# A change to a kernel

A Trainium2 kernel in Tile for eight cores. Each change is traced through the code before it is run; then its result is given, and at the end why.

## The inputs

From the reference program:

~~~python
D_MODEL = 1024
BATCH = 1
SEQ = 256
DEPTH = 2
CHUNK = 64
D_MIX = D_MODEL
D_POOL = D_MIX // 2
POOL_WINDOWS = (2, 4, 8, 16)
N_POOL_GROUPS = len(POOL_WINDOWS)
POOL_GROUP = D_POOL // N_POOL_GROUPS
D_MLSTM = D_MIX - D_POOL
N_MLSTM_HEADS = 4
MLSTM_HEAD_DIM = D_MLSTM // N_MLSTM_HEADS
CONV_WIDTH = 4
D_IN = D_POOL + 4 * D_MLSTM + 2 * N_MLSTM_HEADS
D_FF_DENSE = ((8 * D_MODEL // 3 + 127) // 128) * 128
N_EXPERTS = 8
TOP_K = 2
D_FF_EXPERT = 7 * D_MODEL // 2
N_DENSE_LAYERS = (DEPTH + 1) // 2
N_MOE_LAYERS = DEPTH // 2
ALPHA = (2 * DEPTH) ** 0.25
BETA = (8 * DEPTH) ** -0.25
LN_EPS = 1e-5
kernel_name = "hybrid_pool_mlstm_moe_deepnorm"
~~~

The reference program's inputs, by name, type and shape, before any split over the cores:

~~~text
x: bfloat16 [1, 256, 1024]
w_in: bfloat16 [2, 1024, 2568]
b_gates: bfloat16 [2, 8]
conv_w: bfloat16 [2, 4, 1024]
conv_b: bfloat16 [2, 1024]
pool_w: bfloat16 [2, 4, 128, 128]
pool_scale: bfloat16 [2, 512]
mlstm_g: bfloat16 [2, 512]
w_out: bfloat16 [2, 1024, 1024]
ln1_g: bfloat16 [2, 1024]
ln1_b: bfloat16 [2, 1024]
ln2_g: bfloat16 [2, 1024]
ln2_b: bfloat16 [2, 1024]
wg_dense: bfloat16 [1, 1024, 2816]
wu_dense: bfloat16 [1, 1024, 2816]
wd_dense: bfloat16 [1, 2816, 1024]
w_router: bfloat16 [1, 1024, 8]
b_router: bfloat16 [1, 8]
wg_exp: bfloat16 [1, 8, 1024, 3584]
wu_exp: bfloat16 [1, 8, 1024, 3584]
wd_exp: bfloat16 [1, 8, 3584, 1024]
~~~

## The kernel

This version passes the check below. Parts that the changes do not touch are left out, as marked.

~~~python
from concourse import mybir
import concourse.bass as bass
AF = mybir.ActivationFunctionType
ALU = mybir.AluOpType
AX = mybir.AxisListType
bf = mybir.dt.bfloat16
f32 = mybir.dt.float32
i32 = mybir.dt.int32
M8 = ("core_a", "core_b", "hbm")
ALPHA = 4.0 ** 0.25
EPS = 1e-5
LNEXP = "natural_log_exp_and_others"
GROUPS = [list(range(8))]
PUMPS = (0, 2, 8, 1, 11, 0, 3)
def input_shard_spec():
    return {
        "w_out": (None, None, M8),
        "wg_dense": (None, None, M8),
        "wu_dense": (None, None, M8),
        "wd_dense": (None, M8, None),
        "wg_exp": (None, None, None, "hbm"),
        "wu_exp": (None, None, None, "hbm"),
        "wd_exp": (None, None, "hbm", None),
    }
def kernel(tc, ins, outs):
    nc = tc.nc
    out = outs[0]
    V, S, G, T, SP = nc.vector, nc.scalar, nc.gpsimd, nc.tensor, nc.sync
    pid = nc.partition_id()
    hh = pid // 2
    pp = pid % 2
    NOSYNC = mybir.DependencyInfo(mybir.DependencyClass.NoSync, mybir.DependencyReason.DATA)
    SYNC = mybir.DependencyInfo(mybir.DependencyClass.Sync, mybir.DependencyReason.DATA)
    import contextlib
    es = contextlib.ExitStack()
    with es:
        cp = es.enter_context(tc.sbuf_pool(name="const", bufs=1))
        wp = es.enter_context(tc.sbuf_pool(name="wts", bufs=1))
        ap_ = es.enter_context(tc.sbuf_pool(name="act", bufs=1))
        tp = es.enter_context(tc.sbuf_pool(name="tmp", bufs=1))
        def ctile(shape, dt, name):
            return cp.tile(shape, dt, name=name)
        def act4(shape, dt, name):
            return ap_.tile(shape, dt, name=name, tag="act4", bufs=5)
        def tmp(shape, dt, name, tag=None, bufs=1):
            return tp.tile(shape, dt, name=name, tag=tag or name, bufs=bufs)
        queue, later, gates, sizes = [], [], [], []
        def load(dst, src, kb=256):
            i = SP.dma_start(out=dst, in_=src)
            depth = 6 if len(queue) < 9 else (3 if kb <= 256 else 2)
            if len(queue) >= depth:
                tc.add_manual_dep(i.ins, queue[-depth].ins.name, SYNC, reason="throttle")
            for g in gates:
                tc.add_manual_dep(i.ins, g.ins.name, SYNC, reason="exchange first")
            gates.clear()
            queue.append(i)
            return i
        def pump(n, gate=None):
            for _ in range(min(n, len(later))):
                load(*later.pop(0)())
            if gate is not None:
                gates.append(gate)
        x = ins["x"]
        xtok = act4([128, 2, 1024], bf, "xtok")
        for b in range(2):
            load(xtok[:, b], x[0, b * 128:(b + 1) * 128, :])
        gw = ctile([128, 2, 8, 8], bf, "gw")
        def load_gw(l):
            load(gw[:, l], ins["w_in"][l].rearrange("(k p) f -> p k f", p=128)[:, :, 2560:2568])
        load_gw(0)
        E0 = wp.tile([128, 8, 512], bf, name="E0", tag="s0")
        E1 = wp.tile([128, 8, 512], bf, name="E1", tag="s1")
        E2 = wp.tile([128, 4, 8, 128], bf, name="E2", tag="e2")
        def win(l, col):
            return ins["w_in"][l].rearrange("(k p) f -> p k f", p=128)[:, :, bass.ds(hh * 128 + col, 128)]
        def load_win(l, E):
            load(E[:, :, 0:128], win(l, 512))
            load(E[:, :, 128:256], win(l, 1024))
            load(E[:, :, 256:384], win(l, 1536))
            load(E2[:, l], win(l, 0))
            load(E[:, :, 384:512], win(l, 2048))
        load_win(0, E0)
        def load_wout(l):
            load(E2[:, 2 + l], ins["w_out"][l].rearrange("(k p) f -> p k f", p=128))
        load_wout(0)
        parC = ctile([96, 128], bf, "parC")
        parL = ctile([64, 128], bf, "parL")
        bgraw = ctile([128, 16], bf, "bgraw")
        pw = ctile([128, 2, 128], bf, "pw")
        S.dma_start(out=parC[0:64], in_=ins["conv_w"][:, :, :].rearrange("l j (c p) -> (l j c) p", p=128))
        S.dma_start(out=parC[64:80], in_=ins["conv_b"][:, :].rearrange("l (c p) -> (l c) p", p=128))
        S.dma_start(out=parC[80:88], in_=ins["pool_scale"][:, :].rearrange("l (c p) -> (l c) p", p=128))
        S.dma_start(out=parC[88:96], in_=ins["mlstm_g"][:, :].rearrange("l (c p) -> (l c) p", p=128))
        S.dma_start(out=bgraw[:], in_=ins["b_gates"][:, :].flatten().partition_broadcast(128))
        es.enter_context(tc.manual_schedule(engines={mybir.EngineType.PE}))
        ps = es.enter_context(contextlib.ExitStack())
        pA = ps.enter_context(tc.psum_pool(name="psA", bufs=1))
        def bank(shape, dt, name):
            return pA.tile(shape, dt, name=name, tag="b", bufs=7)
        def warm(n, t=None):
            if n:
                t = t if t is not None else pA.tile([128, 512], f32, name="wm", tag="f", bufs=1)
                for _ in range(n):
                    T.matmul(t[:], zerob[:, 0:128], zerob[:], start=True, stop=True)
# ... lines 105 to 127 left out
        hgb = ctile([128, 8], f32, "hgb")
        cw = lambda l, j, qk: hsel[:, l * 8 + j * 2 + qk: l * 8 + j * 2 + qk + 1]
        pcol = lambda i, l, k: par[:, i * 16 + l * 8 + k: i * 16 + l * 8 + k + 1]
        def sel_gates(l):
            V.tensor_copy(gsel[:, l].rearrange("p k (t o) -> p k t o", o=1), gw[:, l].rearrange("p k (t c) -> p k t c", c=4)[:, :, :, bass.ds(hh, 1)])
        def make_diag(l):
            for qk in range(2):
                for j in range(4):
                    V.tensor_scalar(diag[:, l, qk, j], identb[:], cw(l, j, qk), None, ALU.mult)
        ET = mybir.EngineType
        with tc.manual_schedule(engines={ET.PE, ET.DVE, ET.Pool}):
# ... lines 139 to 144 left out
            for i, nm in enumerate(("ln1_g", "ln1_b", "ln2_g", "ln2_b")):
                G.dma_start(out=parL[i * 16:(i + 1) * 16], in_=ins[nm][:, :].rearrange("l (c p) -> (l c) p", p=128))
            for l in range(2):
                G.dma_start(out=pw[:, l], in_=ins["pool_w"][l, bass.ds(hh, 1)].rearrange("o c d -> (o c) d"))
# ... lines 149 to 186 left out
        V.tensor_tensor(out=band[:], in0=bt[:], in1=xd[:], op=ALU.subtract)
        def seq_mm(items):
            n = len(items)
            for i, (o, l, r, st) in enumerate(items):
                T.matmul(o, l, r, start=st, stop=i == n - 1, skip_group_check=True)
        stc = ctile([128, 2, 2, 33], bf, "stc")
        G.memset(stc[:], 0.0)
        def exchange(rs, rb, nm, cc, sems, dst, S4):
            rq = tmp([128, 256], bf, "rq" + nm, "rqb")
            S.activation(rq[:], rb[:], AF.Square)
# ... lines 197 to 204 left out
            cc.remote_dma_broadcast_einops(S4[:], s4[:], remote_sem=sems[1], repeat="R p t -> S p R t")
            cc.wait_inc(sems[0], 16, acquire=[dst[:]])
            cc.wait_inc(sems[1], 16, acquire=[S4[:]])
        def open_block(outs_, n):
            blk = contextlib.ExitStack()
            cc = blk.enter_context(tc.collective(replica_groups=GROUPS, shared_outs=[o[:] for o in outs_], sems=n))
            return blk, cc
# ... lines 212 to 237 left out
        def gbcols(i, l, nm):
            t = tmp([128, 8, 33], bf, "gb" + nm, "gb")
            V.memset(t[:], 0.0)
            for z in range(2):
                V.tensor_copy(t[:, :, 32 * z:32 * z + 1], par[:, (i + z) * 16 + l * 8:(i + z) * 16 + l * 8 + 8].rearrange("p (k o) -> p k o", o=1))
            return t
        def fold(W, n, gb, sc, col):
            pf = pA.tile([33, 512], f32, name="pf", tag="f", bufs=1)
            for k in range(8):
                T.matmul(pf[:, 0:n], gb[:, k], W[:, k], start=k == 0, stop=k == 7)
            V.tensor_copy(sc[:, col:col + n], pf[:, 0:n])
        def own_norm(rown, rstd, mr, i, l, nm):
            pmr = bank([128, 256], f32, "pmr" + nm)
            for b in range(2):
                T.matmul(pmr[:, b * 128:(b + 1) * 128], mr[:, b:b + 1].to_broadcast([128, 128]), ident[:], start=b == 0, stop=b == 1, skip_group_check=True)
            h = tmp([128, 256], f32, "hown" + nm, "hown", 1)
            V.tensor_tensor(out=h[:], in0=rown[:], in1=rstd[:], op=ALU.mult)
            V.tensor_tensor(out=h[:], in0=h[:], in1=pmr[:], op=ALU.subtract)
            V.tensor_scalar(h[:], h[:], hgb[:, i * 2 + l: i * 2 + l + 1], hgb[:, (i + 1) * 2 + l:(i + 1) * 2 + l + 1], ALU.mult, ALU.add)
            return h
        def mixer(l, XT, E, ln, fill, mid=None, gap=None, pumps=(0, 0)):
            U = E2[:, l]
# ... lines 260 to 383 left out
            V.tensor_tensor_scan(mrep[:], psR[:], zeros[:], 0.0, ALU.max, ALU.max)
            mown = mrep[:, bass.ds(pp * 128, 128)]
            nm = tmp([128, 2, 128], f32, "nm")
            V.tensor_tensor(out=nm[:], in0=maskp[:], in1=mown.unsqueeze(1).to_broadcast([128, 2, 128]), op=ALU.subtract)
# ... lines 388 to 391 left out
            mrow = tmp([1, 128], f32, "mrow")
            V.tensor_copy(mrow[:], mrep[0:1, bass.ds(pp * 128, 128)])
            T.matmul(psM[:], mrow[:], ones[0:1, 0:1], start=True, stop=True)
            em = tmp([128, 1], f32, "em")
            V.tensor_tensor(out=em[:], in0=psM[:], in1=bcol[:, bass.ds(pp, 1)], op=ALU.add)
            V.tensor_scalar(em[:], em[:], -40.0, None, ALU.max)
            S.activation(em[:], em[:], AF.Exp, scale=-2.0)
            kq = tmp([128, 384], bf, "kq")
            cb = lambda z: hsel[:, 16 + 2 * l + z:17 + 2 * l + z]
            V.scalar_tensor_tensor(kq[:, 0:256], psC[:, 1], cb(1), sg[:, 0:256], ALU.add, ALU.mult)
            V.scalar_tensor_tensor(kq[:, 256:384], psC[:, 0, own], cb(0), sg[:, 256:384], ALU.add, ALU.mult)
            psS = bank([128, 2, 128], f32, "psS")
            for i in range(2):
# ... lines 405 to 419 left out
            V.tensor_scalar(dsq[:], dsq[:], dsq[:, 0:1], em[:, 0:1], ALU.mult, ALU.max)
            V.tensor_scalar(dn[:], dsq[:], EPS, mv[:, 1:2], ALU.mult, ALU.add)
            V.tensor_scalar(dn[:], dn[:], 1e-37, None, ALU.max)
            S.activation(dn[:], dn[:], AF.Ln)
            S.activation(dn[:], dn[:], AF.Exp, scale=-0.5)
            hn = tmp([128, 128], f32, "hnm")
            V.scalar_tensor_tensor(hn[:], psN[:, 0:128], mv[:, 0:1], so[:], ALU.subtract, ALU.mult)
            yb = tmp([128, 128], bf, "yb")
            V.tensor_scalar(yb[:], hn[:], dn[:, 0:1], None, ALU.mult)
            blks.append(opener())
            psY = bank([128, 128], bf, "psY")
            T.transpose(psY[:], yb[:], identb[:])
            ysl = V.tensor_scalar(ys[:, 1], psY[:], hsel[:, 22 + l:23 + l], None, ALU.mult)
            pump(pumps[0], ysl)
# ... lines 434 to 437 left out
            pump(pumps[1])
            fv = fill() if ln is None else fill(rstd, mr_)
            pX = bank([128, 256], f32, "pX")
            n = 0
            for j in range(2):
                for h in range(4):
                    T.matmul(pX[:].rearrange("p (a t) -> p a t", a=2), E2[:, 2 + l, j * 4 + h], yg[:, 2 * h:2 * h + 2, j], start=n == 0, stop=n == 7)
                    n += 1
            return blk, cc, pX, ((rstd, mr_, fv) if ln is not None else fv)
        xown = tmp([128, 256], f32, "xown")
        xg = tmp([128, 256], f32, "xg")
        V.tensor_copy(xown[:].rearrange("p (o t) -> p o t", o=1), xT[:, bass.ds(pid, 1), :])
        WG = wp.tile([128, 8, 352], bf, name="WG", tag="s2")
        WU = wp.tile([128, 8, 352], bf, name="WU", tag="s3")
        WD = wp.tile([128, 3, 1024], bf, name="WD", tag="s4")
        for z in range(4):
            load(WG[:, 2 * z:2 * z + 2], ins["wg_dense"][0].rearrange("(k p) f -> p k f", p=128)[:, 2 * z:2 * z + 2])
        for z in range(4):
            load(WU[:, 2 * z:2 * z + 2], ins["wu_dense"][0].rearrange("(k p) f -> p k f", p=128)[:, 2 * z:2 * z + 2])
        for z in range(3):
            n = 128 if z < 2 else 96
            load(WD[0:n, z], ins["wd_dense"][0, z * 128:z * 128 + n, :])
        load_gw(1)
        wr = ctile([128, 8, 8], bf, "wr")
        brow = ctile([128, 8], bf, "brow")
        lnrep = ctile([128, 4, 256], bf, "lnrep")
        gwr = ctile([128, 2, 8, 8], f32, "gwr")
        gws = ctile([128, 2, 8], f32, "gws")
        nse = ctile([128, 8], f32, "nse")
        ce = ctile([128, 8], f32, "ce")
        gwo = ctile([128, 9], bf, "gwo")
        gwf = ctile([128, 8], f32, "gwf")
        gwl = ctile([128, 8], bf, "gwl")
        def later_win(l, E):
            for dst, col in ((E[:, :, 0:128], 512), (E[:, :, 128:256], 1024), (E[:, :, 256:384], 1536), (E2[:, l], 0), (E[:, :, 384:512], 2048)):
                later.append(lambda dst=dst, col=col: (dst, win(l, col)))
            later.append(lambda: (E2[:, 2 + l], ins["w_out"][l].rearrange("(k p) f -> p k f", p=128)))
        later_win(1, E1)
        GUW, DW, slot_of = {}, {}, {}
        slots = ["x%d" % i for i in range(10)] + ["s2", "s3", "s4", "s0", "s1", "e2"] + ["x%d" % i for i in range(5)]
        def slot(shape, name):
            if name not in slot_of:
                slot_of[name] = wp.tile(shape, bf, name=name, tag=slots[len(slot_of)])
            return slot_of[name]
        def load_gu(j, z):
            GUW[j] = slot([128, 2, 8, 256], "gu_%d" % j)
            x_, c = j // 7, j % 7
            src = ins[("wg_exp", "wu_exp")[z]][0, bass.ds(hh + 4 * x_, 1), :, c * 256:(c + 1) * 256]
            return GUW[j][:, z], src.rearrange("o (k p) f -> p (o k) f", p=128), 512
        def load_d(j):
            h = (j % 2) * 2
            DW[j] = slot([128, 4, 1024], "d_%d" % (j // 2))[:, h:h + 2]
            x_, c = j // 7, j % 7
            src = ins["wd_exp"][0, bass.ds(hh + 4 * x_, 1), c * 256:(c + 1) * 256, :]
            return DW[j], src.rearrange("o (f p) d -> p (o f) d", p=128), 512
        for j in range(14):
            later.append(lambda j=j: load_gu(j, 0))
            later.append(lambda j=j: load_gu(j, 1))
            later.append(lambda j=j: load_d(j))
        SP.dma_start(out=wr[:], in_=ins["w_router"][0].rearrange("(k p) e -> p k e", p=128))
        SP.dma_start(out=brow[:], in_=ins["b_router"][0, :].partition_broadcast(128))
        for i, nm in enumerate(("ln1_g", "ln1_b", "ln2_g", "ln2_b")):
            SP.dma_start(out=lnrep[:, i], in_=ins[nm][1].rearrange("(q f) -> q f", q=4).unsqueeze(1).to_broadcast([4, 32, 256]))
        scf = tmp([33, 704], bf, "scf", "sc")
        gbs = []
        def mid0():
            psL = bank([128, 64], bf, "psL")
            T.transpose(psL[:], parL[:], identb[0:64, 0:64])
            V.tensor_copy(par[:, 0:64], psL[:])
            gbs.append(gbcols(0, 0, "10"))
        def fill0():
            V.tensor_copy(hgb[:].rearrange("p (m o) -> p m o", o=1), par[:, 0:64].rearrange("p (m c) -> p m c", c=8)[:, :, bass.ds(pid, 1)])
            V.tensor_scalar(xg[:], xown[:], ALPHA, hgb[:, 0:1], ALU.mult, ALU.mult)
            fold(WU, 352, gbs[0], scf, 352)
        ygs, blks = {}, []
        ygs[0] = act4([128, 8, 2, 128], bf, "yg0")
        R0 = act4([128, 8, 256], bf, "R0")
        S40 = tmp([128, 8, 4], f32, "S40")
        opener = lambda: open_block([ygs[0], R0, S40], 3)
        blk, cc, pX0, _ = mixer(0, xT, E0, None, fill0, mid0, lambda: fold(WG, 352, gbs[0], scf, 0), pumps=PUMPS[0:2])
        r0 = tmp([128, 256], f32, "r0", "rown", 2)
        rs = tmp([128, 256], bf, "rs0", "rs")
        V.scalar_tensor_tensor(rs[:], pX0[:], hgb[:, 0:1], xg[:], ALU.mult, ALU.add)
        rb = tmp([128, 256], bf, "rb0", "rb")
        V.scalar_tensor_tensor(rb[:], xown[:], ALPHA, pX0[:], ALU.mult, ALU.add)
        V.scalar_tensor_tensor(r0[:], xown[:], ALPHA, pX0[:], ALU.mult, ALU.add)
        exchange(rs, rb, "0", cc, cc.sems[1:], R0, S40)
        blk.close()
        pump(PUMPS[2])
        def router_params():
            for z in range(2):
                V.tensor_tensor(out=gwr[:, z], in0=wr[:], in1=par[:, z * 16 + 8:z * 16 + 16].unsqueeze(2).to_broadcast([128, 8, 8]), op=ALU.mult)
                V.tensor_reduce(gws[:, z], gwr[:, z].rearrange("p k e -> p e k"), axis=AX.X, op=ALU.add)
            pse = bank([128, 2, 8], f32, "pse")
            T.matmul(pse[:].rearrange("p z e -> p (z e)"), ones[:], gws[:].rearrange("p z e -> p (z e)"), start=True, stop=True)
            V.tensor_scalar(nse[:], pse[:, 0], -1.0, None, ALU.mult)
            V.tensor_tensor(out=ce[:], in0=pse[:, 1], in1=brow[:], op=ALU.add)
            V.memset(gwo[:], 1.0)
            V.tensor_copy(gwf[:].rearrange("p (o e) -> p o e", o=1), gwr[:, 0, bass.ds(pid, 1), :])
            V.tensor_copy(gwo[:, 0:8], gwf[:])
            V.tensor_tensor(out=gwl[:], in0=gwf[:], in1=gwo[:, 0:8], op=ALU.subtract)
# ... lines 539 to 543 left out
        V.tensor_copy(iotab[:], iota[:])
        V.tensor_scalar(trisb[:], dif[:, 128:256], 0.0, None, ALU.is_gt)
        FT = [(0, 128), (128, 128), (256, 96)]
        pg = []
        for j, (f0, n) in enumerate(FT):
            p = bank([128, 2, 256], f32, "pg%d" % j)
            pg.append(p)
            for z, W in enumerate((WG, WU)):
                for k in range(8):
                    T.matmul(p[0:n, z], W[:, k, f0:f0 + n], R0[:, k], start=z == 0 and k == 0, stop=False, skip_group_check=True)
            if j == 1:
                rstd0, _, st0, mr0, lexp = stats(S40, 0, "0")
                pre = S.preload_act_table_set("silu_and_others")
                tc.add_manual_dep(pre.ins, lexp.ins.name, NOSYNC, reason="table")
# ... lines 558 to 560 left out
        at = tmp([128, 3, 256], bf, "at")
# ... lines 562 to 571 left out
        tc.add_manual_dep(pre.ins, lastsilu.ins.name, NOSYNC, reason="table")
# ... lines 573 to 580 left out
        for i in range(4):
            fsl = (V.tensor_copy if i % 2 == 0 else S.copy)(fs[:, 2 * i:2 * i + 2], pf[i][:])
        pump(0, fsl)
        pump(PUMPS[3])
        fr = act4([128, 8, 256], bf, "fr")
        R2 = act4([128, 8, 256], bf, "R2")
# ... lines 587 to 598 left out
        rs2 = tmp([128, 256], bf, "rs2", "rs")
        V.scalar_tensor_tensor(rs2[:], pa[:], hgb[:, 4:5], hg0[:], ALU.mult, ALU.add)
        rb2 = tmp([128, 256], bf, "rb2", "rb")
        V.scalar_tensor_tensor(rb2[:], h0[:], ALPHA, pa[:], ALU.mult, ALU.add)
        V.scalar_tensor_tensor(r2[:], h0[:], ALPHA, pa[:], ALU.mult, ALU.add)
        warm(2)
        exchange(rs2, rb2, "2", cc, cc.sems[1:], R2, S42)
        blk.close()
        pump(PUMPS[4])
        warm(4)
        def fill1(rs_, m_):
            h = own_norm(r2, rs_, m_, 2, 0, "2")
            warm(4)
            return h
        ygs[1] = act4([128, 8, 2, 128], bf, "yg1")
        RT = act4([128, 8, 148], f32, "RT")
        opener = lambda: open_block([ygs[1], RT], 2)
        blk, cc, pX1, (_, _, x1) = mixer(1, R2, E1, (S42, 1, "2", sci), fill1, pumps=PUMPS[5:7])
        selT = ctile([128, 2, 32], bf, "selT")
        selB = ctile([128, 2, 32], bf, "selB")
        s16 = ctile([128, 16], f32, "s16")
        V.memset(selT[:], 0.0)
        V.memset(selB[:], 0.0)
        V.tensor_reduce(s16[:], ident[:].rearrange("p (r q) -> p q r", q=16), axis=AX.X, op=ALU.add)
        for b in range(2):
            V.tensor_copy(selT[:, b, b * 16:(b + 1) * 16], ident[:, bass.ds(pid * 16, 16)])
            V.tensor_copy(selB[:, b, b * 16:(b + 1) * 16], s16[:])
        gm = ctile([128, 128], f32, "gm")
        V.tensor_reduce(gm[:, 0:32], ident[:].rearrange("p (r q) -> p q r", q=32), axis=AX.X, op=ALU.add)
        V.tensor_scalar(gm[:, 0:32], gm[:, 0:32], 1.0 / 1024, None, ALU.mult)
        for q in range(1, 4):
            V.tensor_copy(gm[:, q * 32:(q + 1) * 32], gm[:, 0:32])
        rb1 = tmp([128, 256], bf, "rb1", "rb")
        V.scalar_tensor_tensor(rb1[:], x1[:], ALPHA, pX1[:], ALU.mult, ALU.add)
        r1 = tmp([128, 256], f32, "r1", "rown", 2)
        V.scalar_tensor_tensor(r1[:], x1[:], ALPHA, pX1[:], ALU.mult, ALU.add)
        rl1 = tmp([128, 256], bf, "rl1", "rs")
        V.tensor_tensor(out=rl1[:], in0=r1[:], in1=rb1[:], op=ALU.subtract)
        r1q = tmp([128, 256], bf, "r1q", "rqb")
        S.activation(r1q[:], rb1[:], AF.Square)
        ptk = bank([128, 2, 128], bf, "ptk")
        for b in range(2):
            T.transpose(ptk[:, b], rb1[:, b * 128:(b + 1) * 128], identb[:])
        pl = bank([128, 2, 10], f32, "pl")
        for b in range(2):
            bs = slice(b * 128, (b + 1) * 128)
            T.matmul(pl[:, b, 0:9], rb1[:, bs], gwo[:], start=b == 0, stop=False, skip_group_check=True)
            T.matmul(pl[:, b, 0:8], rb1[:, bs], gwl[:], start=False, stop=False, skip_group_check=True)
            T.matmul(pl[:, b, 9:10], r1q[:, bs], onesb[:, 0:1], start=False, stop=False, skip_group_check=True)
            T.matmul(pl[:, b, 0:9], rl1[:, bs], gwo[:], start=False, stop=b == 1, skip_group_check=True)
        rt = tmp([128, 148], f32, "rt")
        S.copy(rt[:, 0:128].bitcast(bf), ptk[:].rearrange("p b d -> p (b d)"))
        rtl = V.tensor_copy(rt[:, 128:148], pl[:].rearrange("p b s -> p (b s)"))
        pump(0, rtl)
        cc.remote_dma_broadcast_einops(RT[:], rt[:], remote_sem=cc.sems[1], repeat="R p f -> S p R f")
        cc.wait_inc(cc.sems[1], 16, acquire=[RT[:]])
        blk.close()
        pump(len(later))
        ps.close()
        pB = es.enter_context(tc.psum_pool(name="psB", bufs=1, reuse_waits="tile"))
        gu = [pB.tile([128, 2, 256], f32, name="gu%d" % i) for i in range(4)]
        yq = [pB.tile([128, 512], f32, name="yq%d" % i) for i in range(4)]
        for t in gu + yq[2:]:
            T.matmul((t[:].rearrange("p a t -> p (a t)") if t in gu else t[:]), zerob[:, 0:128], zerob[:], start=True, stop=True)
        tot = tmp([128, 2, 10], f32, "tot")
        V.tensor_reduce(tot[:].rearrange("p b s -> p (b s)"), RT[:, :, 128:148].rearrange("p r s -> p s r"), axis=AX.X, op=ALU.add)
        mu = tmp([128, 2], f32, "mu")
        V.tensor_scalar(mu[:], tot[:, :, 8], 1.0 / 1024, None, ALU.mult)
        vr = tmp([128, 2], f32, "vr")
        V.tensor_tensor(out=vr[:], in0=mu[:], in1=mu[:], op=ALU.mult)
        V.scalar_tensor_tensor(vr[:], tot[:, :, 9], 1.0 / 1024, vr[:], ALU.mult, ALU.subtract)
        V.tensor_scalar(vr[:], vr[:], 0.0, None, ALU.max)
        S.activation(vr[:], vr[:], AF.Ln, bias=epsc[:, 0:1])
        rsd = tmp([128, 2], f32, "rsd")
        S.activation(rsd[:], vr[:], AF.Exp, scale=-0.5)
        hT_tok = act4([128, 2, 1024], bf, "hT_tok")
        nmr = tmp([128, 2], f32, "nmr")
        V.scalar_tensor_tensor(nmr[:], mu[:], -1.0, rsd[:], ALU.mult, ALU.mult)
        for b in range(2):
            S.activation(hT_tok[:, b].rearrange("p (r d) -> p r d", r=8), RT[:].bitcast(bf)[:, :, b * 128:(b + 1) * 128], AF.Identity, scale=rsd[:, b:b + 1], bias=nmr[:, b:b + 1])
        lg = tmp([128, 2, 8], f32, "lg")
        mx = tmp([128, 2, 8], f32, "mx")
        for b in range(2):
            V.scalar_tensor_tensor(lg[:, b], nse[:], mu[:, b:b + 1], tot[:, b, 0:8], ALU.mult, ALU.add)
            V.scalar_tensor_tensor(lg[:, b], lg[:, b], rsd[:, b:b + 1], ce[:], ALU.mult, ALU.add)
            V.max(mx[:, b], lg[:, b])
        lo = tmp([128, 2, 2], f32, "lo")
        V.tensor_copy(lo[:].rearrange("p b (x o) -> p b x o", o=1), lg[:].rearrange("p b (x c) -> p b x c", c=4)[:, :, :, bass.ds(hh, 1)])
        sel = tmp([128, 2, 2], f32, "sel")
        V.tensor_tensor(out=sel[:], in0=lo[:], in1=mx[:, :, 1:2].to_broadcast([128, 2, 2]), op=ALU.is_ge)
        selb = tmp([128, 2, 2], bf, "selb")
        V.tensor_copy(selb[:], sel[:])
        psp = yq[1]
        mm = lambda o, a, r, st, sp: T.matmul(o, a, r, start=st, stop=sp, skip_group_check=True)
        mm(psp[:, 0:2], trisb[:], selb[:, 0], True, False)
        mm(psp[:, 2:4], trisb[:], selb[:, 1], False, False)
        mm(psp[:, 2:4], onesb[:], selb[:, 0], False, False)
        mm(psp[:, 4:6], onesb[:], selb[:, 0], False, False)
        mm(psp[:, 4:6], onesb[:], selb[:, 1], False, True)
        cnts = tmp([1, 6], i32, "cnts")
        V.tensor_scalar(cnts[0:1, 0:2], psp[0:1, 4:6], 1.0, None, ALU.max)
        pos = tmp([128, 6], f32, "pos")
        V.tensor_copy(pos[:], psp[:, 0:6])
        PBs = tmp([128, 2, 2, 2, 256], bf, "PBs", "dg")
        PB, PBw = PBs[:, 0], PBs[:, 1]
        for x_ in range(2):
            for b in range(2):
                V.tensor_scalar(PB[:, x_, b], iotab[:], pos[:, b * 2 + x_:b * 2 + x_ + 1], sel[:, b, x_:x_ + 1], ALU.is_equal, ALU.mult)
        wide = tmp([1, 2], f32, "wide")
        V.tensor_scalar(wide[:], pos[0:1, 4:6], 128.5, 511.0, ALU.is_gt, ALU.mult)
        V.tensor_scalar(cnts[0:1, 2:4], wide[:], 1.0, None, ALU.add)
        V.tensor_scalar(wide[:], pos[0:1, 4:6], 128.5, 127.0, ALU.is_gt, ALU.mult)
        V.tensor_scalar(cnts[0:1, 4:6], wide[:], 1.0, None, ALU.add)
        NR, WR = {}, {}
        for e, eng in (("t", T), ("v", V), ("s", S)):
            for x_ in range(2):
                rg = eng.value_load(cnts[0:1, x_:x_ + 1], min_val=1, max_val=256)
                NR[e, x_] = eng.shape_register(x_)
                eng.move_shape([NR[e, x_]], [[(1, rg)]])
            for x_ in range(2):
                rg = eng.value_load(cnts[0:1, 2 + x_:3 + x_], min_val=1, max_val=512)
                WR[e, x_] = eng.shape_register(2 + x_)
                eng.move_shape([WR[e, x_]], [[(1, rg)]])
        half_n = [T.value_load(cnts[0:1, 4 + x_:5 + x_], min_val=1, max_val=128) for x_ in range(2)]
        cwt = tmp([128, 2, 2], f32, "cwt")
        dl = tmp([128, 2, 2], f32, "dl")
        d2 = tmp([128, 2], f32, "d2")
        V.tensor_tensor(out=dl[:], in0=lo[:], in1=mx[:, :, 0:1].to_broadcast([128, 2, 2]), op=ALU.subtract)
        S.activation(cwt[:], dl[:], AF.Exp)
        V.tensor_tensor(out=d2[:], in0=mx[:, :, 1], in1=mx[:, :, 0], op=ALU.subtract)
        S.activation(d2[:], d2[:], AF.Exp)
        S.activation(d2[:], d2[:], AF.Ln, bias=1.0)
        lexp1 = S.activation(d2[:], d2[:], AF.Exp, scale=-1.0)
        V.tensor_tensor(out=cwt[:], in0=cwt[:], in1=d2[:].unsqueeze(2).to_broadcast([128, 2, 2]), op=ALU.mult)
        heT = [act4([128, 8, 256], bf, "heT%d" % x_) for x_ in range(2)]
        def gather(x_):
            tn, vn, sn = NR["t", x_], NR["v", x_], NR["s", x_]
            for k2 in range(4):
                pgt = gu[k2]
                for z in range(2):
                    k = k2 * 2 + z
                    for b in range(2):
                        T.matmul(pgt[:, z].shape_from_register(tn), hT_tok[:, b, k * 128:(k + 1) * 128], PB[:, x_, b].shape_from_register(tn), start=z == 0 and b == 0, stop=z == 1 and b == 1, skip_group_check=True)
                for z in range(2):
                    k = k2 * 2 + z
                    if z == 0:
                        V.tensor_scalar(heT[x_][:, k].shape_from_register(vn), pgt[:, z].shape_from_register(vn), pcol(0, 1, k), pcol(1, 1, k), ALU.mult, ALU.add)
                    else:
                        S.activation(heT[x_][:, k].shape_from_register(sn), pgt[:, z].shape_from_register(sn), AF.Identity, scale=pcol(0, 1, k), bias=pcol(1, 1, k))
        gather(0)
        gather(1)
        prs = yq[0]
        for dq in range(4):
            for b in range(2):
                T.matmul(prs[dq * 32:(dq + 1) * 32, 0:256], selT[:, b], hT_tok[:, b, dq * 256:(dq + 1) * 256], start=b == 0, stop=b == 1, skip_group_check=True)
        hres = tmp([128, 256], f32, "hres", "xown")
        V.tensor_copy(hres[:], prs[:, 0:256])
        pre = S.preload_act_table_set("silu_and_others")
        tc.add_manual_dep(pre.ins, lexp1.ins.name, NOSYNC, reason="table")
        yTs, yb = [], []
        for x_ in range(2):
            yTs.append(act4([128, 8, 256], bf, "yT_%d" % x_))
            G.memset(yTs[x_][:], 0.0)
            yb.append(act4([128, 2, 1024], bf, "yb_%d" % x_))
            G.memset(yb[x_][:, 1], 0.0)
        PT = tmp([128, 2, 2, 256], bf, "PT")
        aTs = {}
        rot = [0]
        def next_gu():
            rot[0] += 1
            return gu[(rot[0] - 1) % 4]
        def gate_up(i):
            x_, fi = i // 14, i % 14
            W, f, tn = GUW[x_ * 7 + fi // 2], fi % 2, NR["t", x_]
            vn, sn = NR["v", x_], NR["s", x_]
            p = next_gu()
            for z in range(2):
                for k in range(8):
                    T.matmul(p[:, z].shape_from_register(tn), W[:, z, k, f * 128:(f + 1) * 128], heT[x_][:, k].shape_from_register(tn),
                             start=z == 0 and k == 0, stop=z == 1 and k == 7, skip_group_check=True)
            g = tmp([128, 256], bf, "ms", "gsl", 3)
            act = S.activation(g[:], p[:, 0], AF.Silu)
            aT = tmp([128, 256], bf, "aT", bufs=6)
            V.tensor_tensor(out=aT[:], in0=g[:], in1=p[:, 1], op=ALU.mult)
            aTs[i] = aT
            return act
        def down(i):
            x_, fi = i // 14, i % 14
            d, f, tn = DW[x_ * 7 + fi // 2], fi % 2, NR["t", x_]
            aT = aTs.pop(i)
            for c in range(8):
                T.matmul(yq[c // 2][:, (c % 2) * 256:(c % 2 + 1) * 256].shape_from_register(tn), d[:, f, c * 128:(c + 1) * 128], aT[:].shape_from_register(tn),
                         start=fi == 0 and c % 2 == 0, stop=fi == 13 and c % 2 == 1, skip_group_check=True)
            if fi == 13:
                vn, sn = NR["v", x_], NR["s", x_]
                for c in range(8):
                    src, dst = yq[c // 2][:, (c % 2) * 256:(c % 2 + 1) * 256], yTs[x_][:, c]
                    if c % 2 == 0:
                        V.tensor_copy(dst.shape_from_register(vn), src.shape_from_register(vn))
                    else:
                        S.activation(dst.shape_from_register(sn), src.shape_from_register(sn), AF.Copy)
        def token_major(x_, banks):
            T.move_shape([NR["t", 0]], [[(1, half_n[x_])]])
            y, vw, sw = yb[x_], WR["v", x_], WR["s", x_]
            for h in range(2):
                pb = banks[h][:].bitcast(bf)
                for c in range(4):
                    T.transpose(pb[:, c * 128:(c + 1) * 128], yTs[x_][:, h * 4 + c, 0:128], identb[:])
                (V.tensor_copy if h == 0 else S.copy)(y[:, 0, h * 512:(h + 1) * 512], pb[:, 0:512])
            for h in range(2):
                pb = banks[2 + h]
                for c in range(4):
                    T.matmul(pb[:, c * 128:(c + 1) * 128].shape_from_register(NR["t", 0]), yTs[x_][:, h * 4 + c, 128:256], identb[:].shape_from_register(NR["t", 0]),
                             start=c == 0, stop=c == 3, skip_group_check=True)
                if h == 0:
                    V.tensor_copy(y[:, 1, 0:512].shape_from_register(vw), pb[:].shape_from_register(vw))
                else:
                    S.activation(y[:, 1, 512:1024].shape_from_register(sw), pb[:].shape_from_register(sw), AF.Copy)
        sbank = {}
        def scatter(q, x_):
            b, dh = q // 2, q % 2
            if q not in sbank:
                sbank[q] = next_gu()[:].rearrange("p a t -> p (a t)")
            pv, tw = sbank[q], WR["t", x_]
            T.matmul(pv, PT[:, x_, 0, b * 128:(b + 1) * 128], yb[x_][:, 0, dh * 512:(dh + 1) * 512], start=x_ == 0, stop=False, skip_group_check=True)
            T.matmul(pv.shape_from_register(tw), PT[:, x_, 1, b * 128:(b + 1) * 128], yb[x_][:, 1, dh * 512:(dh + 1) * 512].shape_from_register(tw), start=False, stop=x_ == 1, skip_group_check=True)
        todo = []
        for i in range(28):
            lastsilu = gate_up(i)
            todo.append(i)
            if i == 0:
                for x_ in range(2):
                    for b in range(2):
                        V.tensor_scalar(PBw[:, x_, b], PB[:, x_, b], cwt[:, b, x_:x_ + 1], None, ALU.mult)
                ptt = yq[1][:].bitcast(bf)
                for x_ in range(2):
                    for st_ in range(2):
                        for b in range(2):
                            o = (x_ * 2 + st_) * 256 + b * 128
                            T.transpose(ptt[:, o:o + 128], PBw[:, x_, b, st_ * 128:(st_ + 1) * 128], identb[:])
                V.tensor_copy(PT[:].rearrange("p x s t -> p (x s t)"), ptt[:])
            if i == 18:
                token_major(0, [next_gu()[:].rearrange("p a t -> p (a t)") for _ in range(4)])
            if i != 17:
                while todo and i - todo[0] >= 3:
                    down(todo.pop(0))
        for q in range(4):
            if todo:
                down(todo.pop(0))
            scatter((0, 2, 1, 3)[q], 0)
        token_major(1, yq)
        V.tensor_tensor(out=hres[:], in0=hres[:], in1=lnrep[:, 0], op=ALU.mult)
        V.tensor_tensor(out=hres[:], in0=hres[:], in1=lnrep[:, 1], op=ALU.add)
        V.tensor_scalar(hres[:], hres[:], ALPHA, None, ALU.mult)
        pre = S.preload_act_table_set(LNEXP)
        tc.add_manual_dep(pre.ins, lastsilu.ins.name, NOSYNC, reason="table")
        os_ = act4([128, 2, 1024], bf, "os")
        for q in (0, 2, 1, 3):
            b, dh = q // 2, q % 2
            scatter(q, 1)
            (V.tensor_copy if b == 0 else S.copy)(os_[:, b, dh * 512:(dh + 1) * 512], sbank[q])
        orv = act4([128, 2, 1024], bf, "orv")
        oe = act4([128, 8, 256], bf, "oe")
        blk, cc = open_block([orv, oe], 2)
        cc.remote_dma_broadcast_einops(orv[:], os_[:], remote_sem=cc.sems[0], rearrange="R (S q) b f -> S (R q) b f")
        cc.wait_inc(cc.sems[0], 16, acquire=[orv[:]])
        pfi = yq[0]
        for dq in range(4):
            for b in range(2):
                T.matmul(pfi[dq * 32:(dq + 1) * 32, 0:256], selB[:, b], orv[:, b, dq * 256:(dq + 1) * 256], start=b == 0, stop=b == 1, skip_group_check=True)
        rf = tmp([128, 256], f32, "rf", "mean")
        st = tmp([128, 2], f32, "stf")
        V.scalar_tensor_tensor(rf[:], pfi[:, 0:256], 1.0, hres[:], ALU.mult, ALU.add, accum_out=st[:, 0:1])
        rq = tmp([128, 256], f32, "rq", "rstd")
        S.activation(rq[:], rf[:], AF.Square, accum_out=st[:, 1:2])
        pst = yq[1]
        T.matmul(pst[:, 0:2], gm[:], st[:], start=True, stop=True)
        mvf = tmp([128, 2], f32, "mvf")
        V.tensor_copy(mvf[:], pst[:, 0:2])
        vf = tmp([128, 1], f32, "vf")
        V.tensor_tensor(out=vf[:], in0=mvf[:, 0:1], in1=mvf[:, 0:1], op=ALU.mult)
        V.tensor_tensor(out=vf[:], in0=mvf[:, 1:2], in1=vf[:], op=ALU.subtract)
# ... lines 881 to 884 left out
        of = tmp([128, 256], bf, "of")
        V.scalar_tensor_tensor(of[:], rf[:], vf[:, 0:1], lnrep[:, 3], ALU.mult, ALU.add)
        cc.remote_dma_broadcast_einops(oe[:], of[:], remote_sem=cc.sems[1], repeat="R p f -> S p R f")
        cc.wait_inc(cc.sems[1], 16, acquire=[oe[:]])
        blk.close()
        n = 0
        for dq in range(4):
            for b in range(2):
                (SP, S)[n % 2].dma_start(out=out[0, b * 128:(b + 1) * 128, dq * 256:(dq + 1) * 256].rearrange("(r q) f -> q r f", q=16),
                                        in_=oe[dq * 32 + b * 16:dq * 32 + b * 16 + 16])
                n += 1
~~~

## The check

Each version is built for the chip and then run in the instruction-level simulator with its race detector on. The run must end, and the outputs must be finite and agree with the reference within bounds. A version can fail by a data race, a semaphore race, a deadlock, NaN or inf, wrong values, a read of memory that it has not written, or a refusal by the build. The simulator fills memory that was never written with NaN and refuses most reads of bytes that still belong to an earlier tile. Tile gives a tile its slot at its first write; tiles of one tag take their slots in the order in which the code first writes them, while other ready work may be reordered; a deadlock over slots is found when the kernel is built.

## Change 1, to the kernel above

~~~diff
--- before.py
+++ after.py
@@ -11,7 +11,7 @@
 EPS = 1e-5
 LNEXP = "natural_log_exp_and_others"
 GROUPS = [list(range(8))]
-PUMPS = (0, 2, 8, 1, 11, 0, 3)
+PUMPS = (0, 2, 14, 4, 21, 0, 5)
 def input_shard_spec():
     return {
         "w_out": (None, None, M8),
@@ -44,10 +44,10 @@
             return ap_.tile(shape, dt, name=name, tag="act4", bufs=5)
         def tmp(shape, dt, name, tag=None, bufs=1):
             return tp.tile(shape, dt, name=name, tag=tag or name, bufs=bufs)
-        queue, later, gates, sizes = [], [], [], []
-        def load(dst, src, kb=256):
+        queue, later, gates, free = [], [], [], []
+        def load(dst, src):
             i = SP.dma_start(out=dst, in_=src)
-            depth = 6 if len(queue) < 9 else (3 if kb <= 256 else 2)
+            depth = 6 if len(queue) < 9 or free else 4
             if len(queue) >= depth:
                 tc.add_manual_dep(i.ins, queue[-depth].ins.name, SYNC, reason="throttle")
             for g in gates:
@@ -479,21 +479,23 @@
             if name not in slot_of:
                 slot_of[name] = wp.tile(shape, bf, name=name, tag=slots[len(slot_of)])
             return slot_of[name]
-        def load_gu(j, z):
+        def load_gu(j, z, kh):
             GUW[j] = slot([128, 2, 8, 256], "gu_%d" % j)
             x_, c = j // 7, j % 7
-            src = ins[("wg_exp", "wu_exp")[z]][0, bass.ds(hh + 4 * x_, 1), :, c * 256:(c + 1) * 256]
-            return GUW[j][:, z], src.rearrange("o (k p) f -> p (o k) f", p=128), 512
-        def load_d(j):
+            src = ins[("wg_exp", "wu_exp")[z]][0, bass.ds(hh + 4 * x_, 1), kh * 512:(kh + 1) * 512, c * 256:(c + 1) * 256]
+            return GUW[j][:, z, kh * 4:(kh + 1) * 4], src.rearrange("o (k p) f -> p (o k) f", p=128)
+        def load_d(j, f):
             h = (j % 2) * 2
             DW[j] = slot([128, 4, 1024], "d_%d" % (j // 2))[:, h:h + 2]
-            x_, c = j // 7, j % 7
-            src = ins["wd_exp"][0, bass.ds(hh + 4 * x_, 1), c * 256:(c + 1) * 256, :]
-            return DW[j], src.rearrange("o (f p) d -> p (o f) d", p=128), 512
+            x_, r = j // 7, (j % 7) * 256 + f * 128
+            src = ins["wd_exp"][0, bass.ds(hh + 4 * x_, 1), r:r + 128, :]
+            return DW[j][:, f], src.rearrange("o p d -> (o p) d")
         for j in range(14):
-            later.append(lambda j=j: load_gu(j, 0))
-            later.append(lambda j=j: load_gu(j, 1))
-            later.append(lambda j=j: load_d(j))
+            for z in range(2):
+                for kh in range(2):
+                    later.append(lambda j=j, z=z, kh=kh: load_gu(j, z, kh))
+            for f in range(2):
+                later.append(lambda j=j, f=f: load_d(j, f))
         SP.dma_start(out=wr[:], in_=ins["w_router"][0].rearrange("(k p) e -> p k e", p=128))
         SP.dma_start(out=brow[:], in_=ins["b_router"][0, :].partition_broadcast(128))
         for i, nm in enumerate(("ln1_g", "ln1_b", "ln2_g", "ln2_b")):
@@ -653,6 +655,7 @@
         cc.remote_dma_broadcast_einops(RT[:], rt[:], remote_sem=cc.sems[1], repeat="R p f -> S p R f")
         cc.wait_inc(cc.sems[1], 16, acquire=[RT[:]])
         blk.close()
+        free.append(True)
         pump(len(later))
         ps.close()
         pB = es.enter_context(tc.psum_pool(name="psB", bufs=1, reuse_waits="tile"))
@@ -704,22 +707,24 @@
         for x_ in range(2):
             for b in range(2):
                 V.tensor_scalar(PB[:, x_, b], iotab[:], pos[:, b * 2 + x_:b * 2 + x_ + 1], sel[:, b, x_:x_ + 1], ALU.is_equal, ALU.mult)
-        wide = tmp([1, 2], f32, "wide")
-        V.tensor_scalar(wide[:], pos[0:1, 4:6], 128.5, 511.0, ALU.is_gt, ALU.mult)
-        V.tensor_scalar(cnts[0:1, 2:4], wide[:], 1.0, None, ALU.add)
-        V.tensor_scalar(wide[:], pos[0:1, 4:6], 128.5, 127.0, ALU.is_gt, ALU.mult)
-        V.tensor_scalar(cnts[0:1, 4:6], wide[:], 1.0, None, ALU.add)
         NR, WR = {}, {}
         for e, eng in (("t", T), ("v", V), ("s", S)):
             for x_ in range(2):
                 rg = eng.value_load(cnts[0:1, x_:x_ + 1], min_val=1, max_val=256)
                 NR[e, x_] = eng.shape_register(x_)
                 eng.move_shape([NR[e, x_]], [[(1, rg)]])
-            for x_ in range(2):
-                rg = eng.value_load(cnts[0:1, 2 + x_:3 + x_], min_val=1, max_val=512)
-                WR[e, x_] = eng.shape_register(2 + x_)
-                eng.move_shape([WR[e, x_]], [[(1, rg)]])
-        half_n = [T.value_load(cnts[0:1, 4 + x_:5 + x_], min_val=1, max_val=128) for x_ in range(2)]
+        def wide_registers():
+            wide = tmp([1, 2], f32, "wide")
+            V.tensor_scalar(wide[:], pos[0:1, 4:6], 128.5, 511.0, ALU.is_gt, ALU.mult)
+            V.tensor_scalar(cnts[0:1, 2:4], wide[:], 1.0, None, ALU.add)
+            V.tensor_scalar(wide[:], pos[0:1, 4:6], 128.5, 127.0, ALU.is_gt, ALU.mult)
+            V.tensor_scalar(cnts[0:1, 4:6], wide[:], 1.0, None, ALU.add)
+            for e, eng in (("t", T), ("v", V), ("s", S)):
+                for x_ in range(2):
+                    rg = eng.value_load(cnts[0:1, 2 + x_:3 + x_], min_val=1, max_val=512)
+                    WR[e, x_] = eng.shape_register(2 + x_)
+                    eng.move_shape([WR[e, x_]], [[(1, rg)]])
+            return [T.value_load(cnts[0:1, 4 + x_:5 + x_], min_val=1, max_val=128) for x_ in range(2)]
         cwt = tmp([128, 2, 2], f32, "cwt")
         dl = tmp([128, 2, 2], f32, "dl")
         d2 = tmp([128, 2], f32, "d2")
@@ -731,10 +736,10 @@
         lexp1 = S.activation(d2[:], d2[:], AF.Exp, scale=-1.0)
         V.tensor_tensor(out=cwt[:], in0=cwt[:], in1=d2[:].unsqueeze(2).to_broadcast([128, 2, 2]), op=ALU.mult)
         heT = [act4([128, 8, 256], bf, "heT%d" % x_) for x_ in range(2)]
-        def gather(x_):
+        def gather(x_, k2s):
             tn, vn, sn = NR["t", x_], NR["v", x_], NR["s", x_]
-            for k2 in range(4):
-                pgt = gu[k2]
+            for k2 in k2s:
+                pgt = next_gu()
                 for z in range(2):
                     k = k2 * 2 + z
                     for b in range(2):
@@ -745,28 +750,29 @@
                         V.tensor_scalar(heT[x_][:, k].shape_from_register(vn), pgt[:, z].shape_from_register(vn), pcol(0, 1, k), pcol(1, 1, k), ALU.mult, ALU.add)
                     else:
                         S.activation(heT[x_][:, k].shape_from_register(sn), pgt[:, z].shape_from_register(sn), AF.Identity, scale=pcol(0, 1, k), bias=pcol(1, 1, k))
-        gather(0)
-        gather(1)
-        prs = yq[0]
-        for dq in range(4):
-            for b in range(2):
-                T.matmul(prs[dq * 32:(dq + 1) * 32, 0:256], selT[:, b], hT_tok[:, b, dq * 256:(dq + 1) * 256], start=b == 0, stop=b == 1, skip_group_check=True)
+        rot = [0]
+        def next_gu():
+            rot[0] += 1
+            return gu[(rot[0] - 1) % 4]
+        gather(0, range(4))
         hres = tmp([128, 256], f32, "hres", "xown")
-        V.tensor_copy(hres[:], prs[:, 0:256])
+        def residual():
+            prs = next_gu()[:].rearrange("p a t -> p (a t)")
+            for dq in range(4):
+                for b in range(2):
+                    T.matmul(prs[dq * 32:(dq + 1) * 32, 0:256], selT[:, b], hT_tok[:, b, dq * 256:(dq + 1) * 256], start=b == 0, stop=b == 1, skip_group_check=True)
+            V.tensor_copy(hres[:], prs[:, 0:256])
         pre = S.preload_act_table_set("silu_and_others")
         tc.add_manual_dep(pre.ins, lexp1.ins.name, NOSYNC, reason="table")
         yTs, yb = [], []
-        for x_ in range(2):
+        def result_tiles():
+            x_ = len(yb)
             yTs.append(act4([128, 8, 256], bf, "yT_%d" % x_))
             G.memset(yTs[x_][:], 0.0)
             yb.append(act4([128, 2, 1024], bf, "yb_%d" % x_))
             G.memset(yb[x_][:, 1], 0.0)
         PT = tmp([128, 2, 2, 256], bf, "PT")
         aTs = {}
-        rot = [0]
-        def next_gu():
-            rot[0] += 1
-            return gu[(rot[0] - 1) % 4]
         def gate_up(i):
             x_, fi = i // 14, i % 14
             W, f, tn = GUW[x_ * 7 + fi // 2], fi % 2, NR["t", x_]
@@ -837,6 +843,14 @@
                             o = (x_ * 2 + st_) * 256 + b * 128
                             T.transpose(ptt[:, o:o + 128], PBw[:, x_, b, st_ * 128:(st_ + 1) * 128], identb[:])
                 V.tensor_copy(PT[:].rearrange("p x s t -> p (x s t)"), ptt[:])
+            if 5 <= i < 9:
+                gather(1, [i - 5])
+            if i == 10:
+                residual()
+            if i in (9, 15):
+                result_tiles()
+            if i == 11:
+                half_n = wide_registers()
             if i == 18:
                 token_major(0, [next_gu()[:].rearrange("p a t -> p (a t)") for _ in range(4)])
             if i != 17:
~~~

### Trace

1. The hunks in order.
 - `PUMPS` gets new counts.
 - `load` loses `kb`, `sizes` becomes `free`, and the throttle depth becomes 6 or 4.
 - `load_gu` and `load_d` move half pieces, six per `j` instead of three, into the same tags of `wp`.
 - `free.append(True)` comes before the last pump.
 - The code for `wide`, `WR` and `half_n` becomes `wide_registers()`, called at i=11 (`cnts[2:6]`, shape registers 2 and 3).
 - `gather` takes `k2s` and draws banks from `next_gu()`. `gather(1, ...)` runs at i=5..8.
 - `residual()` moves from bank `yq[0]` to a `gu` bank, at i=10.
 - `result_tiles()` runs at i=9 and i=15 (tag `act4`, 5 slots).

2. Do the half loads fill each tile? For `gu_j` the destination is `[:, z, kh*4:(kh+1)*4]`, which is [128,4,256]. The source is 512 rows, so `(k p)` gives k=4. The pairs z,kh = 00, 01, 10, 11 cover all 2×8 blocks. For `load_d`, `r = (j%7)*256 + f*128`, 128 rows by 1024 go to `DW[j][:, f]`, which is [128,1024]. The old `(f p)` split gave the same rows. `slot` returns the stored tile on later calls, and recomputing `DW[j]` gives the same view. The contents are unchanged.

3. Do the pump counts reach a slot still in use, or leave a weight unloaded? `later` holds 6 + 14·6 = 90 entries. The cumulative pumps are 0, 2, 16, 20, 41, 41, 46. E1 and its `w_out` are the first 6, so they are issued by the third pump, before mixer 1. At 46, 40 halves are out: j=0..5 complete (36) and the four of `gu_6`. The tag order is gu0 x0, d0 x1, gu1 x2, gu2 x3, d1 x4, gu3 x5, gu4 x6, d2 x7, gu5 x8, gu6 x9, then d3 in s2. So only x0..x9 are touched before the last pump. The other 44 go out with `pump(len(later))`, after the dense layer and mixer 1.

4. Can those 44 block on SP? d3 s2, gu7 s3, gu8 s4, d4 s0, gu9 s1 and gu10 e2 replace tiles whose printed uses are over. d5 in x0 waits for `gu_0`, last read by gate_up(1). gu11 in x1 waits for d_0, read by downs 0..3. gu12 in x2 waits for gate_up(3). d6 in x3 waits for `gu_2`, gate_up(5). gu13 in x4 waits for d_1, downs 4..7. The first user of the late group is gate_up(20), with j=10. Each awaited reader uses weights queued earlier, so no cycle arises. The throttle names only an older load, `queue[-depth]`.

5. Is anything left of the removed names? `load(*later.pop(0)())` now unpacks two values, matching `load(dst, src)`, and the `later_win` lambdas also return two. No printed line uses `sizes`; lines left out cannot be checked. `free` exists before `load` is called and is empty until the last pump.

6. `act4` with five slots. First writes run RT, hT_tok, heT0, heT1 (i=5), yT_0 and yb_0 (i=9), yT_1 and yb_1 (i=15), os, orv, oe. Suspicion: does hT_tok, now read until `residual()` at i=10, starve the memsets at i=9? Live there are hT_tok, heT0, heT1, with RT dead after `tot` and the hT_tok activations. Two slots are free for yT_0 and yb_0, making five. At i=15 two more are wanted: hT_tok ended at i=10 and heT0 at gate_up(13), so two are free. Neither release depends on yT_1 or yb_1. Then `os` can take yT_0's slot, dead after token_major(0) at i=18. `orv` and `oe` find heT1, yb_0 or yT_1 finished. No cycle.

7. Are result tiles there before use? `x_ = len(yb)` gives 0 and then 1. down(13) runs at i=16 (16−13=3) and writes `yTs[0]`, made at i=9. token_major(0) at i=18 uses `yb[0]`. down(27) and token_major(1) come after the loop. All are ordered in Python, and the memset-then-write overlap on a tile is a tracked dependency.

8. Is heT1 complete before use? gather(1,[0..3]) at i=5,6,7,8 writes k=0..7, and gate_up(14) is its first reader. It reads `hT_tok` and `PB[:, 1]`. `PBw` is the other half of `PBs`, so the i=0 scaling does not overwrite PB. `next_gu` and `rot` are now defined before `gather(0, range(4))`.

9. Bank rotation. gather(0) takes gu0..gu3, gate_up(0) gu0, gate_up(5) gu1, gather(1,[0]) gu2, gate_up(6) gu3, and so on. PE is in written order, and a rewrite waits for the old readers in the tile. Could PE wait on a reader that needs a later PE step? At i=5 the live aT tiles are 2,3,4,5, under 6. At i=18 they are 14..18, five, when token_major takes all four banks. The readers can finish, so the rewrite proceeds.

10. gate_up reads all 256 columns while writing only `tn`. The Trainium skill's PSUM page states that a starting matmul clears bits, not data, so old bytes remain readable. Every `gu` was first zeroed over 512 columns, and later contents (gather, residual, bf16 pairs) are finite. Columns past `tn` of aT are not streamed by `down`.

11. `yq[0]` now loses its early write by prs, and the warm loop covers only `gu + yq[2:]`. Is an unwritten part read? Its first writer becomes down(0) at i=3: c=0 starts over all four quadrants, and c=1 finds clear bits and overwrites. Evacuation after fi=13 reads `vn` columns, loaded from the same `cnts` word as `tn`. token_major(1) writes bf16 0:512 and reads 0:512; pfi writes 0:256 and reads 0:256. No read exceeds its writes.

12. residual: quadrants dq=0..3 each start at b=0 and stop at b=1, filling columns 0:256 on 128 partitions; V copies exactly these. `hres` takes tag `xown`, whose printed readers ended with layer 0, and is next read after token_major(1).

13. `wide_registers`: V writes `cnts[2:6]` before the value_loads of those words, and the words 0:2 loaded earlier are disjoint. `WR` and `half_n` are first used at i=18, after i=11. `half_n` is a local of `kernel`, so `token_major` sees it. `NR["t",0]` is overwritten only at i=18, after down(13).

14. Identity now falls among Silu calls. The Trainium skill's ScalarE page puts identity in every set, so the table stays valid.

15. No fault is found. The riskiest new access is yT_0 and yb_0 at i=9 while hT_tok still lives, since it fills all five slots; it closes because `residual()` at i=10 and gate_up(13) free two before `if i in (9, 15)` fires again. The remaining doubt lies in unseen lines and in register ordering on V and S. The forecast is a pass.

Verdict before the run: it passes the check (chance of passing: 87 in 100).

### Result

The version passed the check.

## Why change 1 passed

A near version deadlocked:

~~~text
concourse.bass_interp.DeadlockException: Deadlock detected!
Tile yb_1_1358 (needed by I-1359, InstMemset from kernel.py::772) is waiting for a slot of tag 'act4' of pool 'act' (bufs=5); all of that tag's slots are held by hT_tok_1209, heT0_1324, yT_0_1352, yT_1_1356, yb_0_1354.
Tile gu_13_1173 (needed by I-1174, InstDMACopy from kernel.py::49) is waiting for a slot of tag 'x4' of pool 'wts' (bufs=1); all of that tag's slots are held by d_1_805.
If the tiles on a line above must be live at the same time, raise bufs= for their tag or give some of them another tag.
[cut]
~~~

From that version to this one:

~~~diff
--- before.py
+++ after.py
@@ -766,5 +766,6 @@
         tc.add_manual_dep(pre.ins, lexp1.ins.name, NOSYNC, reason="table")
         yTs, yb = [], []
-        for x_ in range(2):
+        def result_tiles():
+            x_ = len(yb)
             yTs.append(act4([128, 8, 256], bf, "yT_%d" % x_))
             G.memset(yTs[x_][:], 0.0)
@@ -847,4 +848,6 @@
             if i == 10:
                 residual()
+            if i in (9, 15):
+                result_tiles()
             if i == 11:
                 half_n = wide_registers()
~~~

The tightest place is tag `act4`, which has `bufs=5`. After `RT` is dead, `hT_tok`, `heT0` and `heT1` need slots along with four result tiles. Moving `gather(1, ...)` into the loop (i=5..8) and `residual()` to i=10 keeps `hT_tok` live that long.

The line that keeps it right is `if i in (9, 15):` before `result_tiles()`. At i=9 the order is `hT_tok`, `heT0`, `heT1`, `yT_0`, `yb_0`: exactly five. `residual()` at i=10 is the last reader of `hT_tok`, and `gate_up(13)` of `heT0`, so two slots are free for `yT_1` and `yb_1` at i=15.

The near version made all four tiles by `for x_ in range(2):` before the loop. Its message shows `yb_1` (I-1359, a memset) waiting while `hT_tok`, `heT0`, `yT_0`, `yT_1` and `yb_0` hold the slots. The rule that closes the ring is that tiles of one tag are first written in code order. `heT1`, first written at i=5, therefore queues behind `yb_1`. The ring through `heT1`, which the message does not name, is likely: without `heT1` the gather's banks are not evacuated, and `hT_tok` and `heT0` are not released. The `gu_13` line, waiting for `d_1`, likely follows from that stall.

The trace in hindsight. Step 6 decided it, and step 15 named the same place: five slots full at i=9, two freed before i=15. That is the right cause.

Step 4 is false in "The first user of the late group is gate_up(20)". Of all 44 late pieces the first user is `gate_up(14)`, reading `gu_7`. Of those reusing x0..x4 it is `gate_up(22)`, reading `gu_11`. `gate_up(20)` reads `gu_10`, in tag e2. Each awaited reader still comes earlier, so the step's conclusion stands.

Step 13 is loose in "overwritten only at i=18". `token_major(1, yq)` after the loop runs the same `T.move_shape([NR["t", 0]], ...)` again. Both writes come after `down(13)`, the last use of the old count, so that conclusion stands too.

Step 5 rested on left-out lines for other uses of removed names. The result settles that, and the simulator side of the register-order doubt in step 15. Behaviour on a chip was not run.

To carry over. When a change moves the last reader of a tile, or the first write of another with the same tag, later in the code, list the first writes of that tag in code order and check that each slot needed is released by work that does not itself wait for a tile further down the list.
